# A change to a kernel

A Trainium2 kernel in raw Bass. Each change is traced through the code before it is run; then its result is given, and at the end why.

## The inputs

From the reference program:

~~~python
D_MODEL = 1024
BATCH = 1
SEQ = 512
DEPTH = 1
PLE_DIM = 256
SGU_WIDTH = D_MODEL
SGU_CHUNK = 128
SGU_GROUPS = 8
SGU_GROUP_WIDTH = SGU_WIDTH // SGU_GROUPS
V_DIM = 128
MLA_HEADS = D_MODEL // V_DIM
QK_NOPE = 128
QK_ROPE = 64
QK_DIM = QK_NOPE + QK_ROPE
Q_LORA = 384
KV_LORA = 256
ROPE_THETA = 10000.0
Q_BLOCK = 128
N_EXPERTS = 64
N_GROUPS = 8
EXPERTS_PER_GROUP = N_EXPERTS // N_GROUPS
TOPK_GROUPS = 4
TOP_K = 8
EXPERT_FF = 256
SHARED_FF = 256
ROUTED_SCALE = 2.5
NORM_EPS = 1e-6
LN_EPS = 1e-5
NEG_INF = -1e30
kernel_name = 'hybrid_sgu_mla_moe_block'
_drawn_inputs = setup_inputs
def setup_inputs(seed: int = 0) -> dict:
    key = jax.random.key(seed)
    ks = iter(jax.random.split(key, 48))
    f32 = jnp.float32
    L = DEPTH
    def nrm(shape, fan_in):
        return jax.random.normal(next(ks), shape, f32) * (fan_in ** -0.5)
    def gain(shape):
        return 1.0 + 0.05 * jax.random.normal(next(ks), shape, f32)
    def small(shape, s):
        return s * jax.random.normal(next(ks), shape, f32)
    in_width = sum(_in_sizes())
    x = jax.random.normal(next(ks), (BATCH, SEQ, D_MODEL), f32)
    p = jax.random.normal(next(ks), (L, BATCH, SEQ, PLE_DIM), f32)
    offsets = jax.random.randint(next(ks), (BATCH, 1), 0, 4096, dtype=jnp.int32)
    positions = offsets + jnp.arange(SEQ, dtype=jnp.int32)[None, :]
    return {
        'x': x,
        'p': p,
        'positions': positions,
        'g_mix': gain((L, D_MODEL)),
        'w_in': nrm((L, D_MODEL, in_width), D_MODEL),
        'sgu_ln_g': gain((L, SGU_WIDTH)),
        'sgu_ln_b': small((L, SGU_WIDTH), 0.02),
        'sgu_w': nrm((L, SGU_GROUPS, SGU_CHUNK, SGU_CHUNK), SGU_CHUNK),
        'sgu_b': small((L, SGU_GROUPS, SGU_CHUNK), 0.02),
        'mla_g_qa': gain((L, Q_LORA)),
        'mla_w_qb': nrm((L, Q_LORA, MLA_HEADS * QK_DIM), Q_LORA),
        'mla_g_kva': gain((L, KV_LORA)),
        'mla_w_kvb': nrm((L, KV_LORA, MLA_HEADS * (QK_NOPE + V_DIM)), KV_LORA),
        'qk_g_q_nope': gain((L, QK_NOPE)),
        'qk_g_k_nope': gain((L, QK_NOPE)),
        'qk_g_q_rope': gain((L, QK_ROPE)),
        'qk_g_k_rope': gain((L, QK_ROPE)),
        'w_o': nrm((L, D_MODEL, D_MODEL), D_MODEL),
        'g_ffn': gain((L, D_MODEL)),
        'w_router': nrm((L, D_MODEL, N_EXPERTS), D_MODEL),
        'b_router': small((L, N_EXPERTS), 0.01),
        'w_exp_gate': nrm((L, N_EXPERTS, D_MODEL, EXPERT_FF), D_MODEL),
        'w_exp_up': nrm((L, N_EXPERTS, D_MODEL, EXPERT_FF), D_MODEL),
        'w_exp_down': nrm((L, N_EXPERTS, EXPERT_FF, D_MODEL), EXPERT_FF),
        'w_sh_gate': nrm((L, D_MODEL, SHARED_FF), D_MODEL),
        'w_sh_up': nrm((L, D_MODEL, SHARED_FF), D_MODEL),
        'w_sh_down': nrm((L, SHARED_FF, D_MODEL), SHARED_FF),
        'g_ple_in': gain((L, D_MODEL)),
        'w_ple_gate': nrm((L, D_MODEL, D_MODEL), D_MODEL),
        'w_ple_proj': nrm((L, PLE_DIM, D_MODEL), PLE_DIM),
        'g_ple_out': gain((L, D_MODEL)),
    }
def setup_inputs(seed=0):
    import zlib
    import numpy as np
    out = dict(_drawn_inputs(seed))
    spreads = {}
    factors = {'qk_g_q_rope': 2.764, 'g_ple_in': 8.0, 'g_ple_out': 2.88}
    for name, (base, spread) in spreads.items():
        noise = np.random.default_rng([zlib.crc32(name.encode()), seed]).standard_normal(out[name].shape)
        drawn = base * np.exp(spread * noise) if base else spread * noise
        out[name] = jnp.asarray(drawn.astype(out[name].dtype))
    for name, factor in factors.items():
        out[name] = (out[name] * factor).astype(out[name].dtype)
    return out
~~~

## The kernel

This version passes the check below. Parts that the changes do not touch are left out, as marked.

~~~python
import concourse.bass as bass
from concourse import mybir
# ... lines 3 to 9 stand in the diff
    SEQ, D = a["x"].shape[1], a["x"].shape[2]
    NT, KD = SEQ // P, D // P
    PLE = a["p"].shape[3]
    G = a["sgu_w"].shape[1]
    QL, KVL = a["mla_w_qb"].shape[1], a["mla_w_kvb"].shape[1]
    NOPE, ROPE = a["qk_g_q_nope"].shape[1], a["qk_g_q_rope"].shape[1]
    H = a["mla_w_qb"].shape[2] // (NOPE + ROPE)
    QK, VD, HR = NOPE + ROPE, P, ROPE // 2
    E = a["w_router"].shape[2]
    FF = a["w_exp_gate"].shape[3]
    NG, TOPG, TOPK = 8, 4, 8
# ... lines 21 to 24 left out
    LAT = QL + KVL + ROPE
    KQ, KKV, KF = QL // P, KVL // P, FF // P
    OFF_U, OFF_V, OFF_LAT, OFF_GA, OFF_GB = 0, D, 2 * D, 2 * D + LAT, 3 * D + LAT
    NA = H * NT
# ... lines 29 to 35 stand in the diff
    y_dram = nc.dram_tensor("expert_rows", (SEQ * TOPK, D), F32, kind="Internal").ap()
    ctx = ExitStack()
# ... lines 38 to 43 stand in the diff
            return t[:, at:at + x * y].rearrange("p (x y) -> p x y", x=x)
        def v3(t, at, x, y, z):
# ... lines 46 to 60 stand in the diff
            base += n
            return base - n
        o_qT = take(H * SEQ)
# ... lines 64 to 78 stand in the diff
        wsp = v2(arena, o_qrT, G, P)
        wspT = v2(arena, o_qrT + G * P, G, P)
        latT = v2(arena, o_latT, KQ + KKV, SEQ)
        lat = v2(arena, o_qc, NT, LAT)
        qc = [v3(arena, o_qc + i * NT * 2 * QK, NT, 2, QK) for i in range(2)]
# ... lines 84 to 88 left out
        kpeT = arena[:, o_kpeT:o_kpeT + SEQ]
# ... lines 90 to 99 left out
        work = sb("work", 3328)
# ... lines 101 to 109 left out
        rt = [v3(work, 2 * D + i * 256, NT, 2, HR) for i in range(2)]
        qrot = v3(work, 0, NT, 2, ROPE)
        kprot = v3(work, 512, NT, 2, ROPE)
        ang = [v2(work, D + i * P, NT, HR) for i in range(6)]
        h3 = [work[:, i * D:(i + 1) * D] for i in range(2)]
# ... lines 115 to 121 stand in the diff
        rank = v2(rank_, 0, E, NT)
        wr = sb("wr", KD * E)
        brt = sb("brt", E)
        sm = sb("small", 208)
        smi = sb("smalli", 8, I32)
        NSMALL = 4
        gidx = [sb(f"gidx{i}", 1, U32) for i in range(4)]
        sidx = [sb(f"sidx{i}", 1, U32) for i in range(2)]
# ... lines 130 to 132 left out
        ROWS = [("positions", NT), ("g_mix", KD), ("g_ple_in", KD), ("sgu_b", G), ("mla_g_qa", KQ),
                ("mla_g_kva", KKV), ("qk_g_q_nope", 1), ("qk_g_k_nope", 1)]
        NROW = sum(n for _, n in ROWS)
        col = {}
        for name, n in ROWS:
            first = sum(len_ for _, len_ in ROWS[:len(col)])
            col[name] = sm[:, first:first + n]
        posf, gmix, gple, bsp = col["positions"], col["g_mix"], col["g_ple_in"], col["sgu_b"]
# ... lines 141 to 144 left out
        st = [sm[:, 44 + 4 * i:48 + 4 * i] for i in range(8)]
        ssl, msl = sm[:, 76:88], sm[:, 88:100]
# ... lines 147 to 157 left out
        rt_M = v2(work, D + 768, NT, E)
        rt_gt = work[:, 0:256].rearrange("p (t g h) -> p t g h", t=NT, g=NG)
        rt_eq = work[:, 256:512].rearrange("p (t g h) -> p t g h", t=NT, g=NG)
        g8 = v3(work, 512, NT, NG, 8)
        gs, gr, gm, t8 = (v2(work, 768 + 32 * i, NT, 8) for i in range(4))
# ... lines 163 to 169 stand in the diff
        ld_x = [sem(f"x_loaded{t}") for t in range(NT)]
        ld_small, ld_pos, ld_wsp, ld_ln = sem("small_loaded"), sem("pos_loaded"), sem("wsp_loaded"), sem("ln_loaded")
        ld_late = sem("late_loaded")
        win_ready = [sem(f"win_ready{i}") for i in range(2)]
        const_pool = sem("const_pool")
        dve_step, pool_step = sem("dve_step"), sem("pool_step")
        rms_sq, rms_ms, rms_rt, rms_x = sem("rms_sq"), sem("rms_ms"), sem("rms_rt"), sem("rms_x")
        tr_done, tr_free = sem("tr_done"), [sem(f"tr_free{i}") for i in range(2)]
# ... lines 178 to 187 stand in the diff
        o_ready, ya_add = sem("o_ready"), sem("ya_add")
        ple_ms, ple_rt, ple_n = sem("ple_ms"), sem("ple_rt"), sem("ple_n")
        h2_n, h2_st, pn_st = sem("h2_n"), sem("h2_stored"), sem("pn_stored")
        rt_logit, rt_score, m_ready = sem("rt_logit"), sem("rt_score"), sem("m_ready")
        rk_done, ks_done, rank_ready, R_ready, nb_ready = sem("rk_done"), sem("ks_done"), sem("rank_ready"), sem("R_ready"), sem("nb_ready")
        sh_gu, sh_silu, sh_a, sh_at, sh_aT, sh_dn, sh_y = (sem(f"sh_{n}") for n in ("gu", "silu", "a", "at", "aT", "dn", "y"))
        held = sem("held")
        xg_zero = sem("xg_zero")
        w_gu = [sem(f"w_gu{r}") for r in range(RING)]
        w_dn = [sem(f"w_dn{r}") for r in range(RING)]
        sel_ready, tab_done, tab_sum, idx_ready = sem("sel_ready"), sem("tab_done"), sem("tab_sum"), sem("idx_ready")
        gath = [sem(f"gathered{i}") for i in range(2)]
        scat = [sem(f"scattered{i}") for i in range(2)]
        xt_done, xta, xtb = sem("xt_done"), sem("xt_evac_a"), sem("xt_evac_b")
        gu_done, silu_done, a_ready, at_done, at_ready = sem("gu_done"), sem("silu_done"), sem("a_ready"), sem("at_done"), sem("at_ready")
        dn_done, yA, yB = sem("dn_done"), sem("y_evac_a"), sem("y_evac_b")
        yt_ld = [sem(f"yt_loaded{t}") for t in range(NT)]
        pn_ld, yt_add, yt_red = sem("pn_loaded"), sem("yt_add"), sem("yt_red")
        f_sq, f_ms, f_rt, f_h3 = sem("f_sq"), sem("f_ms"), sem("f_rt"), sem("f_h3")
        g_done, g_sig, g_x, out_st = sem("g_done"), sem("g_sig"), sem("g_x"), sem("out_stored")
        T_H, T_WSP, T_LAT, T_KPE, T_Q = 0, 2 * NT, 2 * NT + 2, 2 * NT + 2 + KQ + KKV, 2 * NT + 3 + KQ + KKV
        T_K = T_Q + 3 * (H // 2)
        T_M = T_K + H
        T_P = T_M + 2 * NT
        T_H2 = T_P + PLE // P
        T_MT = T_H2 + 2 * NT
        T_H3 = T_MT + 2
# ... lines 215 to 220 stand in the diff
            if w < W_Q:
                return 4 * (w + 1)
            if w < W_KV:
                return P_Q + 4 * (w - W_Q + 1)
# ... lines 225 to 227 left out
        def win_count(w):
            return 16 * (w // 2 + 1) + (16 if w % 2 and w >= W_SHGU else 0)
# ... lines 230 to 239 left out
        def _(sp):
            for t in range(NT):
                sp.dma_start(x[:, t, :], a["x"][0, t * P:(t + 1) * P, :]).then_inc(ld_x[t], 16)
            def free(w):
                if w < W_SHGU:
                    sp.wait_ge(pj_done, last_P(w))
                else:
                    sp.wait_ge(sh_gu if w == W_SHGU else sh_dn, NT)
            def chunk(w, dst, src):
                if w >= 2:
# ... lines 250 to 256 stand in the diff
                      w_in[:, off:off + n].rearrange("(k p) n -> p k n", p=P))
            for c in range(4):
                w = W_Q + c
                chunk(w, v2(win, win_at(w), KQ, 2 * QK),
# ... lines 261 to 287 left out
            for g, name in enumerate(("w_sh_gate", "w_sh_up")):
                at0 = win_at(W_SHGU) + g * KD * FF
                sp.dma_start(win[:, at0:at0 + KD * FF],
                             a[name][0].rearrange("(p k) f -> p (k f)", p=P)).then_inc(win_ready[1], 16)
# ... lines 292 to 327 left out
        def _(pool):
            steps = [0]
            def link(ins):
                steps[0] += 1
                ins.then_inc(pool_step, 1)
                pool.wait_ge(pool_step, steps[0])
# ... lines 334 to 338 left out
            for m in (ident, identb):
                pool.affine_select(out=m[:, :], in_=m[:, :], compare_op=ALU.not_equal, fill=1.0, base=0,
                                   pattern=[[-1, P]], channel_multiplier=1)
            pool.affine_select(out=negmask[:, :], in_=negmask[:, :], compare_op=ALU.is_ge, fill=-BIG, base=0,
                               pattern=[[-1, P]], channel_multiplier=1)
            pool.affine_select(out=tri[:, :], in_=tri[:, :], compare_op=ALU.is_ge, fill=0.0, base=-1,
                               pattern=[[1, P]], channel_multiplier=-1).then_inc(const_pool, 1)
# ... lines 346 to 350 left out
            pool.affine_select(out=wsp, in_=wsp, compare_op=ALU.is_ge, fill=0.0, base=0,
                               pattern=[[0, G], [-1, P]], channel_multiplier=1).then_inc(wsp_m, 1)
# ... lines 353 to 355 left out
            for tab, g in ((tabq, gqr), (tabk, gkr)):
                for i, (trig, half) in enumerate(((ang[4], 0), (ang[5], 1), (ang[4], 1), (ang[5], 0))):
                    gain = g[:, half * HR:(half + 1) * HR].unsqueeze(1).broadcast_to([P, NT, HR])
                    last = pool.tensor_tensor(tab[i], trig, gain, ALU.mult)
            link(last)
            pool.memset(addc[:, 0:1], 4096.0)
            pool.memset(addc[:, 1:2], float(4096 * TOPK))
            pool.iota(pcol, pattern=[[0, 1]], base=0, channel_multiplier=1,
# ... lines 364 to 370 stand in the diff
                    return z.unsqueeze(2).broadcast_to([P, NT, 2, HR]) if len(z.shape) == 3 else z
                t1, t2 = rt
                for d, s1, s2, i1, i2, op in ((dst1, src1, src2, 0, 1, ALU.subtract),
                                              (dst2, src2, src1, 2, 3, ALU.add)):
# ... lines 375 to 382 left out
            rotate(kr[:, :, 0:HR], kr[:, :, HR:ROPE], tabk,
                   kprot[:, :, :, 0:HR], kprot[:, :, :, HR:ROPE], True).then_inc(kp_rot, 1)
            pool.wait_ge(ld_ln, 32)
            for t in range(NT):
# ... lines 387 to 397 stand in the diff
                    pool.wait_ge(kp_rot, 1)
                else:
                    pool.wait_ge(tr_done, step_T(c - 1))
# ... lines 401 to 407 stand in the diff
                dst = ya[:, i, h * VD:(h + 1) * VD]
                pool.tensor_tensor(dst, dst, otmp[n % 2], ALU.add).then_inc(ya_add, 1)
            pool.wait_ge(pn_st, 16 * NT)
            pool.memset(ya_[:, 0:2 * D], 0.0).then_inc(xg_zero, 1)
# ... lines 412 to 414 left out
            pool.wait_ge(xg_zero, 1)
            last_token, last_row = pool.to_reg(SEQ - 1), pool.to_reg(SEQ * TOPK - 1)
            def gather(b, q, j):
                pool.wait_ge(idx_ready, at(b, q, 1, j + 1))
# ... lines 419 to 433 stand in the diff
                    scatter(b, q, j - 1)
                if q is not None or j + 3 < E:
                    gather(b, q, j + 3)
            with pool.Fori(0, n_pass) as b:
# ... lines 438 to 451 left out
        def _(act):
            def small(dst, src):
                act.dma_start(dst, src).then_inc(ld_small, 16)
            act.dma_start(pos_i, a["positions"][0].rearrange("(t p) -> t p", p=P)).then_inc(ld_pos, 16)
            first = NT
            for name, n in ROWS[1:]:
                src = a[name][0] if name == "sgu_b" else a[name][0].rearrange("(k p) -> k p", p=P)
                act.dma_start(rows[first:first + n, :], src).then_inc(ld_pos, 16)
                first += n
            act.dma_start(wsp, a["sgu_w"][0].rearrange("g i j -> i g j")).then_inc(ld_wsp, 16)
            small(gqr[:, :], bc(a["qk_g_q_rope"][0], ROPE))
            small(gkr[:, :], bc(a["qk_g_k_rope"][0], ROPE))
            small(brt[:, :], bc(a["b_router"][0], E))
# ... lines 465 to 512 stand in the diff
                if k < KQ + KKV:
                    gain = gqa[:, k:k + 1] if k < KQ else gkva[:, k - KQ:k - KQ + 1]
                    act.activation(latT[:, k, :], bank[4 + T % 2][:, :], ACT.Copy, scale=gain).then_inc(tr_free[T % 2], 1)
                else:
                    act.activation(kpeT, bank[4 + T % 2][:, :], ACT.Copy).then_inc(tr_free[T % 2], 1)
            for s in range(9):
                if s < 8:
                    for t in range(NT):
                        n = P_Q + 4 * s + t
                        act.wait_ge(pj_done, n + 1)
                        if t == 0:
                            if s >= 1:
                                act.wait_ge(qk_ms, s)
                            if s >= 2:
                                act.wait_ge(tr_done, step_T(s - 2))
                            if s == 0:
                                act.wait_ge(ln_v, NT)
                        b_ = bank[n % 4]
                        if s < 4:
                            src = b_[:, 0:2 * QK].rearrange("p (h d) -> p h d", h=2)
                            act.activation(qc[s % 2][:, t], src, ACT.Copy)
                            act.activation(sqc[:, t], src, ACT.Square).then_inc(pj_free[n % 4], 1)
                        else:
# ... lines 536 to 539 left out
                            act.activation(V[:, t, 2 * c:2 * c + 2, :], src[:, :, NOPE:], ACT.Copy).then_inc(pj_free[n % 4], 1)
                if 1 <= s <= 4:
                    c = s - 1
                    for h in range(2):
                        T = T_Q + 3 * c + h
                        act.wait_ge(tr_done, T + 1)
                        act.activation(qT[:, 2 * c + h, :], bank[4 + T % 2][:, :], ACT.Copy, scale=gqk).then_inc(tr_free[T % 2], 1)
# ... lines 547 to 550 left out
            for s in range(NA + 1):
                if s < NA:
# ... lines 553 to 557 left out
                    act.activation(probs[s % 2][:, 0:W], bank[s % 2][:, 0:W], ACT.Exp, bias=nm[:, s % 4:s % 4 + 1],
                                   accum_out=rs[:, s % 4:s % 4 + 1]).then_inc(exp_done, 1)
# ... lines 560 to 571 left out
            for k in range(PLE // P):
                T = T_P + k
# ... lines 574 to 580 left out
            for n in range(2 * NT):
# ... lines 582 to 585 left out
                b_ = bank[(P_PLE + n) % 4]
# ... lines 587 to 618 left out
            def step(b, q, j):
                free = q is None
# ... lines 621 to 652 left out
            def gate(t):
                for half in range(2):
# ... lines 655 to 657 left out
                    act.activation(gt[:, half * 512:(half + 1) * 512], bank[2 * (t % 2) + half][:, :],
                                   ACT.Sigmoid).then_inc(g_sig, 1)
            for t in range(NT):
                act.wait_ge(yt_red, t + 1)
                if t >= 2:
                    act.wait_ge(tr_done, T_H3 + 2 * (t - 1))
                act.activation(h3[t % 2], x[:, t, :], ACT.Square, accum_out=st[0][:, t:t + 1]).then_inc(f_sq, 1)
                act.wait_ge(f_ms, t + 1)
                act.activation(st[2][:, t:t + 1], st[1][:, t:t + 1], ACT.Sqrt).then_inc(f_rt, 1)
# ... lines 667 to 670 left out
        def _(dve):
            steps = [0]
            def link(ins):
                steps[0] += 1
                ins.then_inc(dve_step, 1)
                dve.wait_ge(dve_step, steps[0])
            def mean(dst, src, n, eps):
                return dve.tensor_scalar(dst, src, 1.0 / n, eps, ALU.mult, ALU.add)
            def rep(z, shape, axis):
                return z.unsqueeze(axis).broadcast_to(shape)
            def half_T(T):
                return bank[4 + T % 2][:, :].rearrange("p (k q) -> p k q", k=4)
            dve.wait_ge(const_pool, 2)
# ... lines 684 to 696 stand in the diff
                dve.wait_ge(rms_rt, t + 1)
                link(dve.reciprocal(st[3][:, t:t + 1], st[2][:, t:t + 1]))
# ... lines 699 to 704 stand in the diff
            C2 = float(np.round((TWO_PI - C1) * 2.0 ** 21) / 2.0 ** 21)
            C3 = float(np.float32(TWO_PI - C1 - C2))
            MAGIC, PI = 12582912.0, 3.1415925
            link(dve.tensor_tensor(ang[0], rep(posf, [P, NT, HR], 2), rep(invf, [P, NT, HR], 1), ALU.mult))
            for dst, shift in ((ang[1], 0.0), (ang[3], 0.25)):
                link(dve.tensor_scalar(ang[2], ang[0], 1.0 / TWO_PI, shift, ALU.mult, ALU.add))
                link(dve.tensor_scalar(ang[2], ang[2], MAGIC, MAGIC, ALU.add, ALU.subtract))
                link(dve.scalar_tensor_tensor(dst, ang[2], -C1, ang[0], ALU.mult, ALU.add))
                link(dve.scalar_tensor_tensor(dst, ang[2], -C2, dst, ALU.mult, ALU.add))
                link(dve.scalar_tensor_tensor(dst, ang[2], -C3, dst, ALU.mult, ALU.add))
                link(dve.tensor_scalar(dst, dst, shift * TWO_PI, PI, ALU.add, ALU.min))
# ... lines 716 to 721 stand in the diff
            dve.wait_ge(lat_rt, 1)
            link(dve.reciprocal(msl, ssl))
# ... lines 724 to 731 stand in the diff
                dve.tensor_scalar(st[3][:, t:t + 1], mv[:, t, 1:2], LN_EPS, None, ALU.add).then_inc(ln_ms, 1)
            dve.wait_ge(ln_rt, 1)
            link(dve.reciprocal(st[5], st[4]))
# ... lines 735 to 740 stand in the diff
                dst = ya[:, :, g * P:(g + 1) * P]
                dve.scalar_tensor_tensor(dst, bank[n % 4][:, :].rearrange("p (t c) -> p t c", t=NT),
                                         bsp[:, g:g + 1], dst, ALU.add, ALU.mult).then_inc(pj_free[n % 4], 1)
            for s in range(9):
                if s < 8:
                    dve.wait_ge(pj_free[3], (P_Q + 4 * s) // 4 + 1)
# ... lines 747 to 750 left out
                    if s < 4:
                        mean(msq[:, 8:16], ssq[:, 8:16], ROPE, EPS)
                    mean(msq[:, 0:8], ssq[:, 0:8], NOPE, EPS).then_inc(qk_ms, 1)
                if 1 <= s <= 4:
                    T = T_Q + 3 * (s - 1) + 2
# ... lines 756 to 763 stand in the diff
                        dve.tensor_copy(kT[:, 2 * (s - 5) + h, :], bank[4 + T % 2][:, :]).then_inc(tr_free[T % 2], 1)
                if s < 8:
                    dve.wait_ge(qk_rt, s + 1)
                    n = 16 if s < 4 else 8
# ... lines 768 to 771 left out
                    dve.tensor_tensor(z[:, :, 0:NOPE], z[:, :, 0:NOPE], rep(msq[:, 0:8], [P, 8, NOPE], 2),
                                      ALU.mult).then_inc(qk_n, 1)
            for s in range(NA + 2):
# ... lines 775 to 779 left out
                if s >= 2:
# ... lines 781 to 786 left out
                    dve.scalar_tensor_tensor(otmp[n % 2], bank[2 + n % 2][:, 0:VD], rinv[:, n % 4:n % 4 + 1],
                                             sigb[:, i, h * VD:(h + 1) * VD], ALU.mult, ALU.mult).then_inc(o_ready, 1)
            for T in range(T_M + 1, T_M + 2 * NT, 2):
                t = (T - T_M) // 2
                dve.wait_ge(tr_done, T + 1)
                dve.tensor_copy(hT[:, 4:8, t * P:(t + 1) * P], half_T(T)).then_inc(tr_free[1], 1)
            for c in range(2):
                for t in range(NT):
                    n = P_WO + 4 * c + t
                    dve.wait_ge(pj_done, n + 1)
                    dst = x[:, t, c * 512:(c + 1) * 512]
# ... lines 798 to 873 left out
            def hidden(j, w):
                dst = a_[j % 2].rearrange("q k p -> q p k")
# ... lines 876 to 880 left out
            def sh_out(m):
                dve.wait_ge(sh_dn, m + 1)
                for half in range(2):
                    dst = x[:, m, half * 512:(half + 1) * 512]
# ... lines 885 to 888 left out
            for i in range(2):
                T = T_MT + i
                dve.wait_ge(tr_done, T + 1)
                dve.tensor_copy(MT[:, i * 256:(i + 1) * 256], bank[4 + T % 2][0:E, 0:256]).then_inc(tr_free[T % 2], 1)
            sh_hidden(2)
            dve.wait_ge(rk_done, 1)
            Mv = rt_M.rearrange("p t e -> p e t")
            pr = bank[0][:, 0:NT * E].rearrange("p (t e) -> p e t", t=NT)
            link(dve.scalar_tensor_tensor(rank, pr, 1.0, Mv, ALU.add, ALU.mult))
# ... lines 898 to 904 stand in the diff
            sh_out(0)
            sh_hidden(3)
            dve.wait_ge(ks_done, 1)
# ... lines 908 to 913 left out
            n_pass = dve.value_load(nb_i, min_val=1, max_val=NPASS_MAX)
            def select(b, q, j):
                if q is not None or j >= 2:
                    dve.wait_ge(tab_done, at(b, q, 1, j - 1))
# ... lines 918 to 924 stand in the diff
                if not free or j + 3 < E:
                    select(b, q, j + 3)
                if not free or 0 <= j < E:
# ... lines 928 to 935 left out
                if not free or 1 <= j <= E:
# ... lines 937 to 941 left out
                    dve.tensor_copy(yo[n % 2][:, 512:1024], bank[7][:, :]).then_inc(yB, 1)
                if not free or j + 3 < E:
# ... lines 944 to 950 left out
                    dve.tensor_tensor(gidx[n % 4][:, :], slots[n % 4][:, 0:1], addc[:, 0:1], ALU.add).then_inc(idx_ready, 1)
# ... lines 952 to 961 left out
            def gated(t):
                for half in range(2):
                    dve.wait_ge(g_sig, 2 * t + half + 1)
                    sl = slice(half * 512, (half + 1) * 512)
# ... lines 966 to 968 left out
            for t in range(NT):
# ... lines 970 to 976 left out
                mean(st[1][:, t:t + 1], st[0][:, t:t + 1], D, EPS).then_inc(f_ms, 1)
                dve.wait_ge(f_rt, t + 1)
                link(dve.reciprocal(st[3][:, t:t + 1], st[2][:, t:t + 1]))
                dve.tensor_scalar(h3[t % 2], x[:, t, :], st[3][:, t:t + 1], None, ALU.mult).then_inc(f_h3, 1)
                for half in range(2):
                    T = T_H3 + 2 * t + half
                    dve.wait_ge(tr_done, T + 1)
                    dve.tensor_tensor(hT[:, 4 * half:4 * half + 4, t * P:(t + 1) * P], half_T(T),
                                      rep(gple[:, 4 * half:4 * half + 4], [P, 4, P], 2), ALU.mult).then_inc(tr_free[T % 2], 1)
# ... lines 986 to 989 left out
        def _(pe):
            def transposes(T, srcs, rows=P):
                if T >= 2:
                    pe.wait_ge(tr_free[T % 2], T // 2)
                for i, src in enumerate(srcs):
                    last = pe.transpose(bank[4 + T % 2][0:rows, i * P:(i + 1) * P], src, ident[:, :])
                last.then_inc(tr_done, 1)
            def project(n, pairs, width):
                if n >= 4:
                    pe.wait_ge(pj_free[n % 4], n // 4)
# ... lines 1000 to 1004 left out
            def tok(t):
                return slice(t * P, (t + 1) * P)
            pe.wait_ge(const_pool, 1)
            pe.wait_ge(rows_ready, 1)
            pe.transpose(bank[7][:, 0:NROW], rows[0:NROW, :], ident[0:NROW, 0:NROW]).then_inc(cols_done, 1)
            for t in range(NT):
# ... lines 1011 to 1036 stand in the diff
            pe.wait_ge(kp_rot, 1)
            transposes(T_KPE, [kprot[:, t].rearrange("p h d -> p (h d)") for t in range(NT)])
            pe.wait_ge(ln_v, NT)
            for i in range(2):
                pe.wait_ge(tr_free[i], T_LAT // 2)
            for g in range(G):
                n = P_SGU + g
                project(n, [(wspT[:, g, :], vbuf[:, :, g * P:(g + 1) * P])], 512).then_inc(pj_done, 1)
            for i in range(2):
                pe.wait_ge(tr_free[i], T_Q // 2)
            for s in range(9):
                if s < 8:
                    w = W_Q + s
                    pe.wait_ge(win_ready[w % 2], win_count(w))
                    nk, k0, width = (KQ, 0, 2 * QK) if s < 4 else (KKV, KQ, 512)
                    rhs = v2(win, win_at(w), nk, width)
                    for t in range(NT):
                        project(P_Q + 4 * s + t, [(latT[:, k0 + k, tok(t)], rhs[:, k, :]) for k in range(nk)],
                                width).then_inc(pj_done, 1)
# ... lines 1056 to 1065 left out
            for i in range(4):
                pe.wait_ge(pj_free[i], P_WO // 4)
            for i in range(2):
                pe.wait_ge(tr_free[i], T_M // 2)
            for s in range(NA + 2):
                if s < NA:
# ... lines 1072 to 1075 left out
                    b_ = bank[s % 2]
# ... lines 1077 to 1154 left out
            for m in range(NT + 2):
# ... lines 1156 to 1159 left out
                if m == 2:
                    pe.wait_ge(m_ready, 1)
                    pe.wait_ge(sh_aT, 1)
                    for i in range(2):
                        T = T_MT + i
# ... lines 1165 to 1200 left out
            def step(b, q, j):
                free = q is None
# ... lines 1203 to 1289 left out
~~~

## The check

Each version is built for the chip and then run in the instruction-level simulator with its race detector on. The run must end, and the outputs must be finite and agree with the reference within bounds. A version can fail by a data race, a semaphore race, a deadlock, NaN or inf, wrong values, a read of memory that it has not written, or a refusal by the build. The simulator fills memory that was never written with NaN and refuses most reads of bytes that still belong to an earlier tile.

## Change 1, to the kernel above

~~~diff
--- before.py
+++ after.py
@@ -3,7 +3,7 @@
 from contextlib import ExitStack
 import numpy as np
 def hybrid_block_kernel(nc, a, out):
-    F32, BF16 = mybir.dt.float32, mybir.dt.bfloat16
+    F32, F32R, BF16 = mybir.dt.float32, mybir.dt.float32r, mybir.dt.bfloat16
     I32, U32 = mybir.dt.int32, mybir.dt.uint32
     ALU, ACT, AX = mybir.AluOpType, mybir.ActivationFunctionType, mybir.AxisListType
     P = 128
@@ -29,7 +29,8 @@
     RING = 4
     WGU, WDN = KD * 2 * FF, KF * D
     WEXP = WGU + WDN
-    NPASS_MAX = SEQ // P
+    NS = 104
+    NPASS_MAX = -(-SEQ // NS)
     Q_LOOP = (E - 8) // RING
     h2_dram = nc.dram_tensor("h2_rows", (SEQ, D), F32, kind="Internal").ap()
     pn_dram = nc.dram_tensor("ple_rows", (SEQ, D), F32, kind="Internal").ap()
@@ -38,6 +39,11 @@
     with ctx:
         def sb(name, width, dt=F32):
             return ctx.enter_context(nc.sbuf_tensor(name, [P, width], dt))
+        def sb2(name, width):
+            with nc.sbuf_tensor(name + "_r", [P, width], F32R) as alias:
+                pass
+            t = sb(name, width)
+            return t, alias
         def sem(name):
             return ctx.enter_context(nc.semaphore(name))
         def v2(t, at, x, y):
@@ -46,15 +52,16 @@
             return t[:, at:at + x * y * z].rearrange("p (x y z) -> p x y z", x=x, y=y)
         xr_ = sb("resid", NT * D)
         x = v2(xr_, 0, NT, D)
-        hT_ = sb("hT", KD * SEQ)
+        hT_, hT_r_ = sb2("hT", KD * SEQ)
         hT = v2(hT_, 0, KD, SEQ)
         V = v3(hT_, 0, NT, H, VD)
-        win = sb("win", 2 * 4096)
+        hT_hi = v2(hT_r_, 0, KD, SEQ)
+        win, win_r = sb2("win", 2 * 4096)
         ya_ = sb("ya", NT * D)
         ya = v2(ya_, 0, NT, D)
         xg = [ya_[:, i * D:(i + 1) * D] for i in range(2)]
         yo = [ya_[:, (2 + i) * D:(3 + i) * D] for i in range(2)]
-        arena = sb("arena", RING * WEXP)
+        arena, arena_r = sb2("arena", RING * WEXP)
         base = 0
         def take(n):
             nonlocal base
@@ -64,15 +71,18 @@
         o_kT = take(H * SEQ)
         o_sigb = take(NT * D)
         o_qrT = take(H // 2 * SEQ)
-        o_latT = take((KQ + KKV) * SEQ)
         o_qc = take(2 * NT * 2 * QK)
         o_sq = take(NT * 2 * QK)
         o_spare = take(512)
+        o_tab = take(2 * 4 * NT * HR)
         o_kpeT = take(SEQ)
-        o_tab = take(2 * 4 * NT * HR)
+        o_latT = take((KQ + KKV) * SEQ)
         assert base <= RING * WEXP
         qT, kT = v2(arena, o_qT, H, SEQ), v2(arena, o_kT, H, SEQ)
-        vbuf, siga = v2(arena, o_qT, NT, D), v2(arena, o_kT, NT, D)
+        vbuf = v2(arena, o_qT, NT, D)
+        whi_r = v2(arena_r, o_kT, KD, 512)
+        hT_lo = v2(arena_r, o_kpeT, KD, SEQ)
+        assert o_kpeT + KD * SEQ <= RING * WEXP
         sigb = v2(arena, o_sigb, NT, D)
         hst = [arena[:, o_sigb + i * D:o_sigb + (i + 1) * D] for i in range(4)]
         qrT = v2(arena, o_qrT, H // 2, SEQ)
@@ -115,7 +125,7 @@
         gt = work[:, 2 * D:3 * D]
         ident, tri, ones = sb("ident", P), sb("tri", P), sb("ones", P)
         identb, negmask = sb("identb", P, BF16), sb("negmask", P, BF16)
-        iota = sb("iota", SEQ)
+        iota = sb("iota", (NPASS_MAX - 1) * NS + P)
         R = sb("R", E * NT * 9, BF16)
         Rv = R[:, :].rearrange("p (e t c) -> p e t c", e=E, t=NT)
         rank_ = sb("rank", E * NT)
@@ -163,7 +173,7 @@
         rden = work[:, 896:896 + NT]
         low = v2(work, 900, 8, 8)
         MT = work[0:E, 0:SEQ]
-        cmp_ = work[:, 964:968]
+        cmp_ = work[:, 964:964 + NPASS_MAX]
         addt = sm[:, 176:180]
         pcol = sm[:, 192:193]
         bank = [ctx.enter_context(nc.psum_tensor(f"bank{i}", [P, 512], F32)) for i in range(8)]
@@ -178,10 +188,11 @@
         pj_done, pj_free = sem("pj_done"), [sem(f"pj_free{i}") for i in range(4)]
         lat_sq, lat_ms, lat_rt, lat_n = sem("lat_sq"), sem("lat_ms"), sem("lat_rt"), sem("lat_n")
         ang_r, sincos, tables, kp_rot = sem("ang_r"), sem("sincos"), sem("tables"), sem("kp_rot")
-        rows_ready, cols_done = sem("rows_ready"), sem("cols_done")
+        rows_ready, cols_done, cols_ready = sem("rows_ready"), sem("cols_done"), sem("cols_ready")
+        hi_ready, lo_ready, whi_used, hT_hi_ready = sem("hi_ready"), sem("lo_ready"), sem("whi_used"), sem("hT_hi_ready")
+        ga_sig = sem("gate_a_sigmoid")
         wsp_m = sem("wsp_masked")
         ln_ms, ln_rt, ln_x, ln_v = sem("ln_ms"), sem("ln_rt"), sem("ln_x"), sem("ln_v")
-        ya_g = sem("ya_gated")
         qk_ms, qk_rt, qk_n, q_rot = sem("qk_ms"), sem("qk_rt"), sem("qk_n"), sem("q_rot")
         s_done, nm_ready, exp_done = sem("s_done"), sem("nm_ready"), sem("exp_done")
         pt_done, pt_ready, pv_done = sem("pt_done"), sem("pt_ready"), sem("pv_done")
@@ -215,6 +226,8 @@
         assert T_H3 % 2 == 0 and T_H2 % 2 == 0
         P_SGU, P_Q, P_KV, P_WO, P_PLE = 40, 48, 64, 80, 88
         W_Q, W_KV, W_WO, W_PROJ, W_SHGU, W_SHDN, W_GATE = 10, 14, 18, 20, 21, 22, 23
+        def chunk_width(w):
+            return (QL, KVL + ROPE)[w] if w < 2 else 512
         def win_at(w):
             return (w % 2) * 4096
         def last_P(w):
@@ -250,7 +263,7 @@
                     free(w - 2)
                 sp.dma_start(dst, src).then_inc(win_ready[w % 2], 16)
             cols = [(OFF_LAT, QL), (OFF_LAT + QL, KVL + ROPE)]
-            for off in (OFF_U, OFF_V, OFF_GA, OFF_GB):
+            for off in (OFF_V, OFF_U, OFF_GA, OFF_GB):
                 cols += [(off, 512), (off + 512, 512)]
             for w, (off, n) in enumerate(cols):
                 chunk(w, v2(win, win_at(w), KD, n),
@@ -364,7 +377,7 @@
                       allow_small_or_imprecise_dtypes=True)
             pool.iota(addt, pattern=[[P, NT]], base=-4096, channel_multiplier=0,
                       allow_small_or_imprecise_dtypes=True)
-            pool.iota(iota[:, :], pattern=[[1, SEQ]], base=0, channel_multiplier=0,
+            pool.iota(iota[:, :], pattern=[[1, (NPASS_MAX - 1) * NS + P]], base=0, channel_multiplier=0,
                       allow_small_or_imprecise_dtypes=True).then_inc(const_pool, 1)
             def rotate(src1, src2, tab, dst1, dst2, dup):
                 def full(z):
@@ -387,11 +400,6 @@
                 pool.wait_ge(ln_x, t + 1)
                 link(pool.tensor_tensor(vbuf[:, t, :], vbuf[:, t, :], lng, ALU.mult))
                 pool.tensor_tensor(vbuf[:, t, :], vbuf[:, t, :], lnb, ALU.add).then_inc(ln_v, 1)
-            pool.wait_ge(pj_free[NT - 1], 8)
-            for g in range(G):
-                pool.wait_ge(pj_free[g % 4], 10 + g // 4 + 1)
-                sl = slice(g * P, (g + 1) * P)
-                pool.tensor_tensor(ya[:, :, sl], ya[:, :, sl], siga[:, :, sl], ALU.mult).then_inc(ya_g, 1)
             for c in range(4):
                 pool.wait_ge(qk_n, c + 1)
                 if c == 0:
@@ -401,7 +409,8 @@
                 z = qc[c % 2]
                 rotate(z[:, :, :, NOPE:NOPE + HR], z[:, :, :, NOPE + HR:QK], tabq,
                        qrot[:, :, :, 0:HR], qrot[:, :, :, HR:ROPE], False).then_inc(q_rot, 1)
-            pool.wait_ge(ya_g, G)
+            for i in range(4):
+                pool.wait_ge(pj_free[i], P_Q // 4)
             for n in range(NA):
                 h, i = divmod(n, NT)
                 pool.wait_ge(o_ready, n + 1)
@@ -419,15 +428,15 @@
                 if q is not None or j >= 2:
                     pool.wait_ge(xt_done, at(b, q, 1, j - 1))
                 pool.sem_inc(held, 1)
-                pool.indirect_dma_start(xg[j % 2], None, h2_dram,
-                                        bass.IndirectOffsetOnAxis(gidx[j % 4][:, 0:1], 0),
+                pool.indirect_dma_start(xg[j % 2][0:NS], None, h2_dram,
+                                        bass.IndirectOffsetOnAxis(gidx[j % 4][0:NS, 0:1], 0),
                                         bounds_check=last_token, oob_is_err=False).then_inc(gath[j % 2], 16)
             def scatter(b, q, j):
                 pool.wait_ge(yA, at(b, q, 1, j + 1))
                 pool.wait_ge(yB, at(b, q, 1, j + 1))
                 pool.sem_inc(held, 1)
-                pool.indirect_dma_start(y_dram, bass.IndirectOffsetOnAxis(sidx[j % 2][:, 0:1], 0),
-                                        yo[j % 2], None,
+                pool.indirect_dma_start(y_dram, bass.IndirectOffsetOnAxis(sidx[j % 2][0:NS, 0:1], 0),
+                                        yo[j % 2][0:NS], None,
                                         bounds_check=last_row, oob_is_err=False).then_inc(scat[j % 2], 16)
             def step(b, q, j):
                 if q is not None or 1 <= j <= E:
@@ -465,48 +474,73 @@
             small(wr[:, :], a["w_router"][0].rearrange("(p k) e -> p (k e)", p=P))
             act.dma_start(lng, bc(a["sgu_ln_g"][0], D)).then_inc(ld_ln, 16)
             act.dma_start(lnb, bc(a["sgu_ln_b"][0], D)).then_inc(ld_ln, 16)
+            def hT_evac(t):
+                for T in (T_H + 2 * t, T_H + 2 * t + 1):
+                    act.wait_ge(tr_done, T + 1)
+                    act.activation(hT_hi[:, 4 * (T % 2):4 * (T % 2) + 4, t * P:(t + 1) * P],
+                                   bank[4 + T % 2][:, :].rearrange("p (k q) -> p k q", k=4), ACT.Copy).then_inc(hT_hi_ready, 1)
+            def split(w):
+                n = chunk_width(w)
+                act.wait_ge(win_ready[w % 2], win_count(w))
+                for k in range(KD):
+                    if w >= 1:
+                        act.wait_ge(whi_used, KD * (w - 1) + k + 1)
+                    act.activation(whi_r[:, k, 0:n], v2(win, win_at(w), KD, n)[:, k, :], ACT.Copy,
+                                   scale=gmix[:, k:k + 1]).then_inc(hi_ready, 1)
             for t in range(NT):
                 act.wait_ge(ld_x[t], 16)
                 act.activation(hst[t], x[:, t, :], ACT.Square, accum_out=st[0][:, t:t + 1]).then_inc(rms_sq, 1)
                 act.wait_ge(rms_ms, t + 1)
                 act.activation(st[2][:, t:t + 1], st[1][:, t:t + 1], ACT.Sqrt).then_inc(rms_rt, 1)
+                if t >= 1:
+                    hT_evac(t - 1)
+            act.wait_ge(cols_ready, 1)
+            split(0)
+            hT_evac(NT - 1)
             act.wait_ge(ang_r, 2)
             act.activation(ang[5], ang[1], ACT.Sin).then_inc(sincos, 1)
             act.activation(ang[4], ang[3], ACT.Sin).then_inc(sincos, 1)
+            def evac(w, t):
+                act.wait_ge(pj_done, 4 * w + t + 1)
+                b_ = bank[t]
+                half = slice((w % 2) * 512, (w % 2 + 1) * 512)
+                if w == 0:
+                    act.activation(lat[:, t, 0:QL], b_[:, 0:QL], ACT.Copy)
+                    act.activation(trash(t * QL, QL), b_[:, 0:QL], ACT.Square,
+                                   accum_out=ssl[:, t:t + 1]).then_inc(pj_free[t], 1)
+                elif w == 1:
+                    act.activation(lat[:, t, QL:LAT], b_[:, 0:KVL + ROPE], ACT.Copy)
+                    act.activation(trash(NT * QL + t * KVL, KVL), b_[:, 0:KVL], ACT.Square,
+                                   accum_out=ssl[:, NT + t:NT + t + 1])
+                    act.activation(trash(NT * (QL + KVL) + t * ROPE, ROPE), b_[:, KVL:KVL + ROPE], ACT.Square,
+                                   accum_out=ssl[:, 2 * NT + t:2 * NT + t + 1]).then_inc(pj_free[t], 1)
+                elif w < 4:
+                    act.activation(vbuf[:, t, half], b_[:, :], ACT.Gelu_apprx_tanh).then_inc(pj_free[t], 1)
+                elif w < 6:
+                    act.activation(ya[:, t, half], b_[:, :], ACT.Gelu_apprx_tanh).then_inc(pj_free[t], 1)
+                elif w < 8:
+                    act.activation(b_[:, :], b_[:, :], ACT.Sigmoid).then_inc(ga_sig, 1)
+                else:
+                    act.activation(sigb[:, t, half], b_[:, :], ACT.Sigmoid).then_inc(pj_free[t], 1)
+            def trash(first, n):
+                return arena[:, o_sigb + first:o_sigb + first + n]
+            act.wait_ge(tr_done, T_WSP)
+            for w in range(W_Q):
+                for t in range(NT):
+                    if t == NT - 1 and w + 1 < W_Q:
+                        split(w + 1)
+                    evac(w, t)
+                    if w == 2 and t == 1:
+                        act.wait_ge(lat_ms, 3)
+                        act.activation(ssl, msl, ACT.Sqrt).then_inc(lat_rt, 1)
+                    if w == 4 and t == 2:
+                        act.wait_ge(ln_ms, NT)
+                        act.activation(st[4], st[3], ACT.Sqrt).then_inc(ln_rt, 1)
             for i in range(2):
                 T = T_WSP + i
                 act.wait_ge(tr_done, T + 1)
                 act.activation(wspT[:, 4 * i:4 * i + 4, :], bank[4 + T % 2][:, :].rearrange("p (g i) -> p g i", g=4),
                                ACT.Copy).then_inc(tr_free[T % 2], 1)
-            for t in range(NT):
-                act.wait_ge(pj_done, t + 1)
-                act.activation(lat[:, t, 0:QL], bank[t][:, 0:QL], ACT.Copy)
-                act.activation(arena[:, o_latT + t * QL:o_latT + (t + 1) * QL], bank[t][:, 0:QL], ACT.Square,
-                               accum_out=ssl[:, t:t + 1]).then_inc(pj_free[t], 1)
-            for t in range(NT):
-                act.wait_ge(pj_done, NT + t + 1)
-                act.activation(lat[:, t, QL:LAT], bank[t][:, 0:KVL + ROPE], ACT.Copy)
-                act.activation(arena[:, o_latT + 4 * QL + t * KVL:o_latT + 4 * QL + (t + 1) * KVL], bank[t][:, 0:KVL], ACT.Square, accum_out=ssl[:, NT + t:NT + t + 1])
-                act.activation(kpeT[:, t * ROPE:(t + 1) * ROPE], bank[t][:, KVL:KVL + ROPE], ACT.Square,
-                               accum_out=ssl[:, 2 * NT + t:2 * NT + t + 1]).then_inc(pj_free[t], 1)
-            act.wait_ge(lat_ms, 3)
-            act.activation(ssl, msl, ACT.Sqrt).then_inc(lat_rt, 1)
-            for w in range(2, 6):
-                for t in range(NT):
-                    act.wait_ge(pj_done, 4 * w + t + 1)
-                    c = w % 2
-                    dst = (ya if w < 4 else vbuf)[:, t, c * 512:(c + 1) * 512]
-                    act.activation(dst, bank[t][:, :], ACT.Gelu_apprx_tanh).then_inc(pj_free[t], 1)
-            act.wait_ge(ln_ms, NT)
-            act.activation(st[4], st[3], ACT.Sqrt).then_inc(ln_rt, 1)
-            for w in range(6, 10):
-                for t in range(NT):
-                    act.wait_ge(pj_done, 4 * w + t + 1)
-                    if w == 8 and t == 0:
-                        act.wait_ge(tr_done, T_WSP)
-                    c = w % 2
-                    dst = (siga if w < 8 else sigb)[:, t, c * 512:(c + 1) * 512]
-                    act.activation(dst, bank[t][:, :], ACT.Sigmoid).then_inc(pj_free[t], 1)
             for k in range(KQ + KKV + 1):
                 T = T_LAT + k
                 act.wait_ge(tr_done, T + 1)
@@ -684,13 +718,20 @@
             dve.wait_ge(ld_pos, 16 * len(ROWS))
             dve.tensor_copy(rows[0:NT, :], pos_i).then_inc(rows_ready, 1)
             dve.wait_ge(cols_done, 1)
-            link(dve.tensor_copy(sm[:, 0:NROW], bank[7][:, 0:NROW]))
+            dve.tensor_copy(sm[:, 0:NROW], bank[7][:, 0:NROW]).then_inc(cols_ready, 1)
+            dve.wait_ge(cols_ready, 1)
             def h_evac(t):
                 for half in range(2):
                     T = T_H + 2 * t + half
-                    dve.wait_ge(tr_done, T + 1)
-                    dve.tensor_tensor(hT[:, 4 * half:4 * half + 4, t * P:(t + 1) * P], half_T(T),
-                                      rep(gmix[:, 4 * half:4 * half + 4], [P, 4, P], 2), ALU.mult).then_inc(tr_free[T % 2], 1)
+                    dve.wait_ge(hT_hi_ready, T + 1)
+                    ks, q = slice(4 * half, 4 * half + 4), slice(t * P, (t + 1) * P)
+                    dve.tensor_tensor(hT_lo[:, ks, q], half_T(T), hT_hi[:, ks, q].bitcast(F32), ALU.subtract).then_inc(tr_free[T % 2], 1)
+            def split(w):
+                n = chunk_width(w)
+                for k in range(KD):
+                    dve.wait_ge(hi_ready, KD * w + k + 1)
+                    dve.scalar_tensor_tensor(v2(win_r, win_at(w), KD, n)[:, k, :], v2(win, win_at(w), KD, n)[:, k, :],
+                                             gmix[:, k:k + 1], whi_r[:, k, 0:n].bitcast(F32), ALU.mult, ALU.subtract).then_inc(lo_ready, 1)
             for t in range(NT):
                 dve.wait_ge(rms_sq, t + 1)
                 mean(st[1][:, t:t + 1], st[0][:, t:t + 1], D, EPS).then_inc(rms_ms, 1)
@@ -699,6 +740,7 @@
                 dve.tensor_scalar(hst[t], x[:, t, :], st[3][:, t:t + 1], None, ALU.mult).then_inc(rms_x, 1)
                 if t >= 1:
                     h_evac(t - 1)
+            split(0)
             h_evac(NT - 1)
             TWO_PI = 2 * np.pi
             C1 = 6.28125
@@ -716,6 +758,8 @@
                 dve.tensor_scalar(dst, dst, -PI, None, ALU.max).then_inc(ang_r, 1)
             link(dve.tensor_tensor(gqk, gqn, gkn, ALU.mult))
             link(dve.tensor_scalar(gqk, gqk, SCALE, None, ALU.mult))
+            split(1)
+            split(2)
             dve.wait_ge(pj_free[NT - 1], 2)
             for i, n in enumerate((QL, KVL, ROPE)):
                 mean(msl[:, i * NT:(i + 1) * NT], ssl[:, i * NT:(i + 1) * NT], n, EPS).then_inc(lat_ms, 1)
@@ -724,8 +768,10 @@
             for i, (o, n) in enumerate(((0, QL), (QL, KVL), (QL + KVL, ROPE))):
                 dst = lat[:, :, o:o + n]
                 dve.tensor_tensor(dst, dst, rep(msl[:, i * NT:(i + 1) * NT], [P, NT, n], 2), ALU.mult).then_inc(lat_n, 1)
-            for t in range(NT):
-                dve.wait_ge(pj_free[t], 6)
+            split(3)
+            split(4)
+            for t in range(NT):
+                dve.wait_ge(pj_free[t], 4)
                 dve.bn_stats(bst[t % 2][:, 0:6], vbuf[:, t, 0:512])
                 link(dve.bn_stats(bst[t % 2][:, 6:12], vbuf[:, t, 512:1024]))
                 link(dve.bn_aggr(mv[:, t, :], bst[t % 2]))
@@ -735,6 +781,16 @@
             for t in range(NT):
                 dve.tensor_scalar(vbuf[:, t, :], vbuf[:, t, :], mv[:, t, 0:1], st[5][:, t:t + 1],
                                   ALU.subtract, ALU.mult).then_inc(ln_x, 1)
+            split(5)
+            split(6)
+            for w in (6, 7):
+                for t in range(NT):
+                    if t == NT - 1:
+                        split(w + 1)
+                    dve.wait_ge(ga_sig, 4 * (w - 6) + t + 1)
+                    dst = ya[:, t, (w % 2) * 512:(w % 2 + 1) * 512]
+                    dve.tensor_tensor(dst, dst, bank[t][:, :], ALU.mult).then_inc(pj_free[t], 1)
+            split(9)
             for g in range(G):
                 n = P_SGU + g
                 dve.wait_ge(pj_done, n + 1)
@@ -756,8 +812,6 @@
                     dve.wait_ge(tr_done, T + 1)
                     dve.tensor_copy(qrT[:, s - 1, :], bank[4 + T % 2][:, :]).then_inc(tr_free[T % 2], 1)
                 elif s >= 5:
-                    if s == 5:
-                        dve.wait_ge(ya_g, G)
                     for h in range(2):
                         T = T_K + 2 * (s - 5) + h
                         dve.wait_ge(tr_done, T + 1)
@@ -898,7 +952,7 @@
             dve.tensor_scalar(rank_[:, :], rank_[:, :], -1.0, None, ALU.add).then_inc(rank_ready, 1)
             link(dve.tensor_reduce(cmp_[:, 0:1], bank[0][:, NT * E:NT * E + E], AX.X, ALU.max))
             for i in range(1, NPASS_MAX):
-                last = dve.tensor_scalar(cmp_[:, i:i + 1], cmp_[:, 0:1], float(P * i), None, ALU.is_gt)
+                last = dve.tensor_scalar(cmp_[:, i:i + 1], cmp_[:, 0:1], float(NS * i), None, ALU.is_gt)
             link(last)
             link(dve.tensor_reduce(cmp_[:, 0:1], cmp_[:, 1:NPASS_MAX], AX.X, ALU.add))
             dve.tensor_scalar(nb_i, cmp_[0:1, 0:1], 1.0, None, ALU.add).then_inc(nb_ready, 1)
@@ -918,7 +972,7 @@
                 e = j if q is None else q * RING + j
                 r_ = rank[:, e, :] if q is None else rank[:, bass.ds(e, 1), :].rearrange("p o t -> p (o t)")
                 dve.tensor_tensor(S_[j % 2], rep(r_, [P, NT, P], 2),
-                                  iota[:, bass.ds(b * P, P)].unsqueeze(1).broadcast_to([P, NT, P]),
+                                  iota[:, bass.ds(b * NS, P)].unsqueeze(1).broadcast_to([P, NT, P]),
                                   ALU.is_equal).then_inc(sel_ready, 1)
             def step(b, q, j):
                 free = q is None
@@ -1011,26 +1065,34 @@
                 pe.wait_ge(rms_x, t + 1)
                 for half in range(2):
                     transposes(T_H + 2 * t + half, blocks(hst[t], half))
+            def z_chunk(slot, width, free, before):
+                lo = v2(win_r, win_at(slot), KD, width)
+                for t in range(NT):
+                    if free is None:
+                        for i in range(2):
+                            pe.wait_ge(tr_free[i], t + 1)
+                    else:
+                        pe.wait_ge(pj_free[t], free)
+                    for k in range(KD):
+                        if t == 0:
+                            pe.wait_ge(lo_ready, before + k + 1)
+                        x_hi, x_lo = hT_hi[:, k, tok(t)], hT_lo[:, k, tok(t)]
+                        w_hi, w_lo = whi_r[:, k, 0:width], lo[:, k, :]
+                        b_ = bank[t][:, 0:width]
+                        pe.matmul(b_, x_hi, w_hi, start=(k == 0), stop=False)
+                        last = pe.matmul(b_, x_lo, w_hi, start=False, stop=False)
+                        if t == NT - 1:
+                            last.then_inc(whi_used, 1)
+                        last = pe.matmul(b_, x_hi, w_lo, start=False, stop=(k == KD - 1))
+                    last.then_inc(pj_done, 1)
+            z_chunk(0, QL, None, 0)
+            z_chunk(1, KVL + ROPE, 1, KD)
+            with pe.Fori(1, W_Q // 2) as i:
+                for slot in range(2):
+                    z_chunk(slot, 512, i * 2 + slot, i * (2 * KD) + slot * KD)
             pe.wait_ge(wsp_m, 1)
             for i in range(2):
                 transposes(T_WSP + i, [wsp[:, g, :] for g in range(4 * i, 4 * i + 4)])
-            for i in range(2):
-                pe.wait_ge(tr_free[i], NT)
-            def z_chunk(slot, width, free, ready):
-                pe.wait_ge(win_ready[slot], ready)
-                rhs = v2(win, win_at(slot), KD, width)
-                for t in range(NT):
-                    if free is not None:
-                        pe.wait_ge(pj_free[t], free)
-                    for k in range(KD):
-                        last = pe.matmul(bank[t][:, 0:width], hT[:, k, tok(t)], rhs[:, k, :],
-                                         start=(k == 0), stop=(k == KD - 1))
-                    last.then_inc(pj_done, 1)
-            z_chunk(0, QL, None, 16)
-            z_chunk(1, KVL + ROPE, 1, 16)
-            with pe.Fori(1, W_Q // 2) as i:
-                for slot in range(2):
-                    z_chunk(slot, 512, i * 2 + slot, i * 16 + 16)
             pe.wait_ge(lat_n, 3)
             for k in range(KQ + KKV):
                 transposes(T_LAT + k, [lat[:, t, k * P:(k + 1) * P] for t in range(NT)])
~~~

### Trace

1. Hunks in order.
 - F32R is added, and NS=104 gives NPASS_MAX = ceil(512/104) = 5.
 - `sb2` makes an F32R alias for hT, win and arena.
 - The arena order changes: `o_tab` precedes `o_kpeT`, and `o_latT` is last. `siga` goes; `whi_r` (at o_kT) and `hT_lo` (at o_kpeT) come in.
 - iota becomes 544 wide and `cmp_` 5 wide.
 - Semaphores cols_ready, hi_ready, lo_ready, whi_used, hT_hi_ready and ga_sig are added; ya_g is removed.
 - V chunks load before U chunks.
 - Pool loses its gating loop, and gather/scatter use 104 rows.
 - ACT gains `hT_evac`, `split` and `evac`; DVE gains lo parts and gating from PSUM.
 - PE issues three F32R matmuls per k, and the wsp transposes move after the projections.

2. Arena sums. qT 0, kT 4096, sigb 8192, qrT 12288, qc 14336, sq 17408, spare 18944, tab 19456, kpeT 20480, latT 20992, end 23552. RING*WEXP = 4*(4096+2048) = 24576. `hT_lo` spans 20480..24576, exactly inside the assert. `whi_r` takes 8*512 = 4096, all of kT. `trash` reaches 4*(384+256+64) = 2816 from o_sigb, inside 4096. tab stays clear of hT_lo. Users of unnamed places, such as lng, are in lines left out.

3. Does the alias cost space or land elsewhere? The alias is opened and closed, then `t` of equal byte width is opened. With a scoped allocator both take one address and the peak does not rise. Growth is 128 B of iota, so no sum is needed.

4. Operand legality. `hT_hi` and `whi_r` are written by ACT through F32R views; `hT_lo` and the low weights in `win_r` by DVE through F32R views. All four PE operands therefore have F32R writers, and widths 384, 320 and 512 fit one bank. `half_T(T)` is the only PSUM input of the subtract, within the Trainium skill's limit of one PSUM tensor input for VectorE. The in-place Sigmoid writes fp32 to PSUM, which is legal.

5. Prologue. ACT at t=1 runs `hT_evac(0)`, waiting tr_done 1 and 2, which PE raises after rms_x 1; that was raised before DVE's `h_evac(0)`. DVE waits hT_hi_ready T+1 and then raises tr_free. Thus ACT and DVE never read bank 4 or 5 together, and PE's T=2 waits tr_free[0] ≥ 1. At t=3 DVE finishes h_evac(2), so T=6,7 pass; ACT does split(0) and hT_evac(3), DVE does split(0) and h_evac(3). No cycle. gmix is read after `act.wait_ge(cols_ready, 1)`.

6. Weight split, chunk 0. ACT waits win_ready[0] ≥ 16, writes whi k and raises hi_ready. DVE waits k+1, reads win and whi, and overwrites win k in place; ACT's read is complete by then. PE waits lo_ready k+1 at t=0. For t it waits both tr_free ≥ t+1, which covers hT_hi and hT_lo for that token block.

7. May ACT overwrite whi early? split(1) waits whi_used k+1, raised at t=3 by the `x_lo, w_hi` matmul; the only later matmul of that k reads w_lo. DVE's read of whi precedes lo_ready, on which PE waited. The write is ordered after both readers. SP reloads win after last_P = 4*(w+1) pj_done, so the low weights are used up as well.

8. Fori counts. i=1: slot 0 needs pj_free 2 and lo_ready 17..24; slot 1 needs 3 and 25..32. i=4, slot 1: pj_free 9, lo_ready 73..80. DVE raises 8 per split over splits 0..9, i.e. 80. Every count matches chunk w.

9. Could ACT, DVE and PE lock?
 - w=0: ACT evacuates t=0..2, then split(1) needs PE's w=0, t=3 matmuls, which need no evacuation; then evac(0,3).
 - w=1: split(2) needs whi_used 16. PE needs lo_ready 16 (DVE split(1)) and pj_free[3] ≥ 1, already raised.
 - w=2: ACT waits lat_ms 3 after evac(2,1). DVE has done split(2) and passes pj_free[3] ≥ 2, so lat_ms comes. lat_rt then releases DVE toward split(3), before ACT's split(3) at t=3 needs anything of it.
 - w=4: ACT waits ln_ms after t=2. DVE has done split(4), and pj_free ≥ 4 came from evac(3,3).
 - w=6: DVE multiplies t=0..2, then split(7) meets ACT's split(7) before evac(6,3). PE's t=3 needs pj_free[3] ≥ 6 from evac(5,3).
 - w=7 repeats this with split(8). split(9) meets ACT at w=8, and w=9 has no split.

 No cycle appears.

10. pj_free is raised by ACT for w≤5, DVE for 6 and 7, ACT for 8 and 9. Can increments mix? ACT's ninth on bank t follows pj_done of w=8, which PE issued after pj_free[t] ≥ 8. The chain orders them.

11. Gate and ya. ga_sig is raised after the in-place Sigmoid; DVE reads bank[t] then, and PE rewrites it after pj_free. ya is written by ACT in w=4,5, and PE waited on those evacuations before w=6. Is DVE's later SGU read of ya safe after its own write, given that the skill says the DRAIN does not protect a same-engine read-after-write? PE's w=8 waited pj_free ≥ 8 for every t, and DVE waits pj_done 41, issued after that. It is ordered by semaphore.

12. Removed ya_g waits. kT over old siga: siga is gone, and whi's last PE reads precede the T_K transposes in order (MATMULs complete in program order by the skill). Pool's `pj_free[i] ≥ P_Q//4` = 12 covers both SGU writes per bank before ya additions. latT and kpeT over hT_lo: ACT writes after tr_done 11 and up, behind z_chunk 9 on PE. `trash` over hst is held by `act.wait_ge(tr_done, T_WSP)` = 8.

13. wsp transposes T=8,9 now follow the loop; tr_free is 4 each from h_evac, matching T//2. ACT's evacuation also follows its loop, and the later PE waits at T_LAT//2 = 5 are met.

14. Passes of 104. Selection covers ranks b*104..b*104+127, but only rows 0..103 are gathered or scattered. Ranks 104..127 are taken again as rows 0..23 of the next pass. Rows 104..127 of xg hold zeros from the memset of `ya_[:, 0:2 * D]`, so no NaN. Last iota slice ends at 4*104+128 = 544, the width. Last pass covers 416..519, so 511 is reached; thresholds 104*i for i=1..4 count passes correctly. `cmp_` 964..968 starts where `low` (900+64) ends; the S_ placement is left out.

15. Values. h no longer carries g_mix, but the weights do in both parts. hi*hi + lo*hi + hi*lo drops only lo*lo. U·sigmoid(gate a)·(SGU+b) is the same product in another order.

16. No fault stands. The riskiest new access is whi_r's reuse per k, closed by `act.wait_ge(whi_used, KD * (w - 1) + k + 1)`. Remaining doubt lies in the alias allocation, F32R build rules and left-out placements. The forecast is a pass.

Verdict before the run: it passes the check (chance of passing: 82 in 100).

### Result

The version passed the check.

## Why change 1 passed

A near version read memory that it had not written, or went out of bounds:

~~~text
RuntimeError: Attempt to read data for sbuf tensor hT (id: 8) accessed memory that's potentially conflicting with
  - hT_r (line 43, 
~~~

From that version to this one:

~~~diff
--- before.py
+++ after.py
@@ -81,5 +81,5 @@
         qT, kT = v2(arena, o_qT, H, SEQ), v2(arena, o_kT, H, SEQ)
         vbuf = v2(arena, o_qT, NT, D)
-        whi, whi_r = v2(arena, o_kT, KD, 512), v2(arena_r, o_kT, KD, 512)
+        whi_r = v2(arena_r, o_kT, KD, 512)
         hT_lo = v2(arena_r, o_kpeT, KD, SEQ)
         assert o_kpeT + KD * SEQ <= RING * WEXP
@@ -726,5 +726,5 @@
                     dve.wait_ge(hT_hi_ready, T + 1)
                     ks, q = slice(4 * half, 4 * half + 4), slice(t * P, (t + 1) * P)
-                    dve.tensor_tensor(hT_lo[:, ks, q], half_T(T), hT[:, ks, q], ALU.subtract).then_inc(tr_free[T % 2], 1)
+                    dve.tensor_tensor(hT_lo[:, ks, q], half_T(T), hT_hi[:, ks, q].bitcast(F32), ALU.subtract).then_inc(tr_free[T % 2], 1)
             def split(w):
                 n = chunk_width(w)
@@ -732,5 +732,5 @@
                     dve.wait_ge(hi_ready, KD * w + k + 1)
                     dve.scalar_tensor_tensor(v2(win_r, win_at(w), KD, n)[:, k, :], v2(win, win_at(w), KD, n)[:, k, :],
-                                             gmix[:, k:k + 1], whi[:, k, 0:n], ALU.mult, ALU.subtract).then_inc(lo_ready, 1)
+                                             gmix[:, k:k + 1], whi_r[:, k, 0:n].bitcast(F32), ALU.mult, ALU.subtract).then_inc(lo_ready, 1)
             for t in range(NT):
                 dve.wait_ge(rms_sq, t + 1)
~~~

The easiest place to break is a read of aliased bytes under the wrong name. `sb2` gives hT, win and arena each a second F32R tensor meant to share the same bytes. ACT writes the rounded activations as `hT_hi`, a view of `hT_r_`, and the rounded weights as `whi_r`, a view of `arena_r`. DVE must read both back as fp32.

The passing lines do so through the writer's own name: `hT_hi[:, ks, q].bitcast(F32)` and `whi_r[:, k, 0:n].bitcast(F32)`. The near version read `hT[:, ks, q]` and `whi[:, k, 0:n]`. Its message refuses a read of `hT` that conflicts with `hT_r`; among the lines that differ, the only read of `hT` is the operand of the `hT_lo` subtract, and the version without it passes. The rule is read from the message and the repair: the simulator refuses most reads, under an overlapping tensor name, of bytes last written under another one. The message names only hT; failure of the `whi` read alone is not run.

The weights keep the rule too: SP loads `win`, ACT and DVE read `win`, DVE writes `win_r`, PE reads `win_r`. Order holds because ACT waits `whi_used` before reusing whi, and PE waits `lo_ready`.

The trace in hindsight. The forecast was right. Step 4 came nearest: it matched PE's four operands to writers under the F32R names, but never asked under which name DVE reads `hT_hi` and `whi_r`, the point the near version failed on. Steps 6 to 9 closed the handshake; their counts hold: `lo_ready` ends at 10 × 8 = 80, and `whi_used` 16 gates the last k of `split(2)`. Step 3 rested on a guess about the scoped allocator, and step 14 left the placement of S_ open because its lines are left out. The pass settles, for the simulator and build, the doubts of step 16 on the alias allocation, F32R build rules and placements; it settles nothing on the chip.

To carry over. When a change gives one buffer a second tensor name in another dtype, check for every read that it uses the name under which those bytes were last written, with a bitcast of that view where the other dtype is needed.
